# A change to a kernel

A Trainium2 kernel in raw Bass. Each change is traced through the code before it is run; then its result is given, and at the end why.

## The inputs

From the reference program:

~~~python
D_MODEL = 1024
BATCH = 1
SEQ = 256
DEPTH = 2
GRID_W = 64
MEM_LEN = 256
HEAD_DIM = 64
DA_HEADS = 4
DA_VDIM = 2 * HEAD_DIM
DA_QK = DA_HEADS * 2 * HEAD_DIM
DA_V = DA_HEADS * DA_VDIM
Q_BLOCK = 128
NA_HEADS = 8
NA_W = NA_HEADS * HEAD_DIM
NA_WIN_ROWS = 8
NA_WIN_COLS = 16
NA_QCOLS = 16
NA_KCOLS = 32
SC_W = 512
SC_K = 3
N_BRANCH = 3
BRANCH_W = 512
IN_SPLITS = (DA_QK, DA_QK, DA_V, NA_W, NA_W, NA_W, SC_W, SC_W, SC_W, N_BRANCH * D_MODEL)
IN_COLS = 7680
XA_HEADS = 4
XA_DIM = D_MODEL // XA_HEADS
D_FF = 2816
FFN_K = 3
ROPE_THETA = 10000.0
LN_EPS = 1e-5
D_MIX = D_MODEL
GLA_HEADS = 4
GLA_DK = 64
GLA_DV = 128
GLA_QK = GLA_HEADS * GLA_DK
GLA_WIDTH = GLA_HEADS * GLA_DV
GLA_LOWRANK = 16
GLA_TAU = 16.0
GLA_CHUNK = 64
SSD_HEADS = 8
SSD_HEADDIM = 64
SSD_WIDTH = SSD_HEADS * SSD_HEADDIM
SSD_GROUPS = 2
SSD_STATE = 64
SSD_BC = SSD_GROUPS * SSD_STATE
SSD_CONV = 4
SSD_CONV_DIM = SSD_WIDTH + 2 * SSD_BC
SSD_CHUNK = 128
D_FF_2 = 3584
N_EXPERTS = 8
TOP_K = 2
EPS = 1e-6
def setup_inputs(seed=0):
    out = dict(first_inputs(seed))
    for name, value in second_inputs(seed + 1).items():
        if name != "x":
            out[name + "_2"] = value
    return out
def setup_inputs(seed=0):
    import zlib
    import numpy as np
    out = dict(_drawn_inputs(seed))
    spreads = {}
    factors = {'lam_q1': 3.766,
     'lam_q2': 4.191,
     'lam_k2': 5.825,
     'subln_g': 8.0,
     'rpb': 8.0,
     'ffn_conv_b': 7.385,
     'norm1_w_2': 3.745,
     'gla_a_b_2': 5.076,
     'gla_norm_w_2': 8.0,
     'conv_b_2': 6.269,
     'ssd_norm_w_2': 26.762,
     'norm2_w_2': 3.473,
     'final_norm_w_2': 23.072,
     'd_skip_2': 30.057}
    for name, (base, spread) in spreads.items():
        noise = np.random.default_rng([zlib.crc32(name.encode()), seed]).standard_normal(out[name].shape)
        drawn = base * np.exp(spread * noise) if base else spread * noise
        out[name] = __import__('jax').numpy.asarray(drawn.astype(out[name].dtype))
    for name, factor in factors.items():
        out[name] = (out[name] * factor).astype(out[name].dtype)
    return out
~~~

## The kernel

This version passes the check below. Parts that the changes do not touch are left out, as marked.

~~~python
import math
from contextlib import ExitStack, contextmanager
import numpy as np
import concourse.bass as bass
from concourse import mybir
F32 = mybir.dt.float32
F32R = mybir.dt.float32r
ALU = mybir.AluOpType
ACT = mybir.ActivationFunctionType
AX = mybir.AxisListType
P = 128
TOK = 256
D = 1024
KD = D // P
DEPTH = 2
ALPHA = (2.0 * DEPTH) ** 0.25
SLOTS = 9
CH = 2048
# ... lines 19 to 21 left out
EC = 896
ETILES = EC // P
# ... lines 24 to 35 left out
NARROW = 40
POOL_LOW = range(3, 14)
DT_AT = 32
class Follow:
    def __init__(self, eng, own, given=()):
        self.eng, self.own, self.last = eng, own, own
        self.here, self.followed = {s.name: 1 for s in given}, set()
    def now(self, sem):
        return self.here.get(sem.name, 0)
    def bump(self, sem, by=1):
        self.followed.add(sem.name)
        self.here[sem.name] = self.here.get(sem.name, 0) + by
    def next(self, sem, by=1):
        self.bump(sem, by)
        return self.now(sem)
    def count(self, sem):
        self.last = sem if sem is not None else self.own
        self.bump(self.last)
        return self.last
    @contextmanager
    def trip(self, per):
        start = dict(self.here)
        yield
        wrong = {s: self.here.get(s, 0) - start.get(s, 0) for s in set(self.here) | set(per)
                 if s in self.followed and per.get(s, 0) != self.here.get(s, 0) - start.get(s, 0)}
        if wrong:
            BAD.append((per, wrong))
        for s in set(per) - self.followed:
# ... lines 64 to 70 stand in the diff
B_ALL = B_SN + 4
LAYER1 = {
# ... lines 73 to 117 left out
def program(nc, io):
    w_in, w_branch, w_mix, xa_q, xa_kv, xa_o, ffn_in, ffn_out = (
        io[n] for n in ("w_in", "w_branch", "w_mix_out", "xa_q", "xa_kv", "xa_o", "ffn_w_in", "ffn_w_out"))
    with ExitStack() as ctx:
# ... lines 122 to 125 left out
        def sem(name):
            return ctx.enter_context(nc.semaphore(name))
        def tiles(ap, k):
            return ap.rearrange("p (k t) -> p k t", k=k)
# ... lines 130 to 137 left out
        merged = tiles(work[:, CH:2 * CH], KD)
        bias = work[:, 0:3072].rearrange("p (h j c) -> p h j c", h=8, j=6)
        memT = sb("memT", KD, TOK)
        kb = sb("kb", 4, TOK)
# ... lines 142 to 145 left out
        scores = sb("scores", 2, 512)
        probs = sb("probs", 2, 512)
        const = sb("const", C_ALL)
# ... lines 149 to 151 left out
        par2 = [par[:, l * B_ALL:(l + 1) * B_ALL] for l in range(DEPTH)]
# ... lines 153 to 172 left out
        with ExitStack() as loads:
            with ExitStack() as twin:
                xs = [in_scope(twin, n, KD, TOK, dt=F32R) for n in ("xs_hi", "xs_lo")]
# ... lines 176 to 185 left out
            with ExitStack() as mixer:
                qa, ka, qb, gb, gc, hc = (in_scope(mixer, n, 4, TOK) for n in ("qa", "ka", "qb", "gb", "gc", "hc"))
# ... lines 188 to 205 left out
        ident = const[:, C_ID:C_ID + P]
# ... lines 207 to 209 left out
        eps1, eps2, one = (const[:, c:c + 1] for c in (C_EPS1, C_EPS2, C_ONE))
        banks = ctx.enter_context(nc.psum_tensor("bank", [P, 8, 512], F32))
        bank = [banks[:, b, :] for b in range(8)]
        alr = scores[:, 1, 0:TOK]
# ... lines 214 to 216 left out
        ktok = [hc[:, 2 * m:2 * m + 2, :] for m in range(2)]
        att = flat[:, 4096:5120].rearrange("p (a h t) -> p a h t", a=2, h=4)
        spare = [[qhalf[a][m][:, :, :].rearrange("p k t -> p (k t)") for m in range(2)] for a in range(2)]
        states = spare[0][0][:, 0:768].rearrange("p (n j v) -> p n j v", n=3, j=2)
        cmg, btok, state = tiles(spare[0][1][:, 0:512], 2), spare[0][1][:, 512:640], spare[1][0][:, 0:512]
# ... lines 222 to 227 stand in the diff
        logit, best, placef, pair = small[:, 0:16], small[:, 16:32], small[:, 32:48], small[:, 48:56]
        htok = work[:, CH:2 * CH].rearrange("p (t d) -> p t d", t=2)
        ye = memT[:, 4:8, :].rearrange("p k t -> p (k t)")
        select, weigh = (tiles(kb[:, i, :], 2) for i in range(2))
        esilu, eact = flat[:, 0:EC], flat[:, 1024:1024 + EC]
        both = tiles(banks[:, 6:8, :].rearrange("p b c -> p (b c)")[:, 0:EC], ETILES)
        back = kb[:, 2, :]
        slots = const[:, C_IOTA:C_IOTA + P]
        w_loaded = [sem(f"w_loaded{s}") for s in range(6)]
        w_used = [sem(f"w_used{s}") for s in range(6)]
        bank_full = [sem(f"bank_full{b}") for b in range(8)]
        bank_free = [sem(f"bank_free{b}") for b in range(8)]
        tensor_step, vector_step, scalar_step, pool_step = (sem(n + "_step") for n in ("tensor", "vector", "scalar", "pool"))
        inputs_in, mem_in, par_in, bias_in, par2_in = (sem(n) for n in ("inputs_in", "mem_in", "par_in", "bias_in", "par2_in"))
# ... lines 242 to 256 left out
        mod_scaled, folded, mods_full, mods_taken = sem("mod_scaled"), sem("folded"), sem("mods_full"), sem("mods_taken")
# ... lines 258 to 260 left out
        product_ready, act_hi_ready = ([sem(f"{n}{i}") for i in range(2)] for n in ("product_ready", "act_hi_ready"))
        part_hi, part_done, gate_silu, turn_ready, turned, eact_hi_ready, eact_ready = (sem(n) for n in (
            "part_hi", "part_done", "gate_silu", "turn_ready", "turned", "eact_hi_ready", "eact_ready"))
# ... lines 264 to 271 stand in the diff
            "conv_in", "conv_silu", "dt_ln", "dta_ready", "seg_ready", "seg_exp", "ssd_in", "state_in"))
        back_full, back_free, result_full, result_free, part_taken = (sem(n) for n in (
# ... lines 274 to 278 left out
        free = w_used + bank_free + [result_free, down_done]
# ... lines 280 to 339 left out
        def _(sp):
# ... lines 341 to 345 left out
            def load(pieces, s, loaded=w_loaded, apart=None):
# ... lines 347 to 352 left out
                dst = tiles(ring(s)[:, 0:k * n], k)
# ... lines 354 to 380 left out
            for l in range(DEPTH):
# ... lines 382 to 392 left out
                else:
                    sp.dma_start(router_w[:, :, :], kpn(io["router_w_2"][0])).then_inc(router_in, 16)
                    def experts():
                        for e in range(EXPERTS):
                            for c, (kind, step, i) in enumerate(PARTS):
                                if kind == "down":
                                    part = kpn(wd[0, e, step * EC:(step + 1) * EC, :])[:, 2 * i:min(2 * i + 2, ETILES), :]
                                else:
                                    part = kpn((wg if kind == "gate" else wu)[0, e])[:, 2 * i:2 * i + 2, step * EC:(step + 1) * EC]
# ... lines 402 to 407 left out
        def _(pool):
# ... lines 409 to 419 left out
            pool.wait_ge(windows_out, 16 * DEPTH)
# ... lines 421 to 426 left out
            for l in range(DEPTH):
                with f.trip(LAYERS[l]):
# ... lines 429 to 431 left out
                    pool.dma_start(par[:, :], io["par1"][l]).then_inc(par_in, 16)
                    for side in range(2):
                        for h in range(8):
# ... lines 435 to 437 left out
                            pool.dma_start(bias[64 * side:64 * side + 64, h], src).then_inc(bias_in, 16)
                    pool.wait_ge(mean_ready, f.now(mean_ready) + 2)
                    f.bump(mean_ready, 3)
# ... lines 441 to 443 left out
            f.bump(x_ready)
# ... lines 445 to 450 stand in the diff
                pool.wait_ge(chunk_hi, count + 1)
                pool.wait_ge(chunk_lo, count)
                pool.tensor_tensor(ring_low[:, at, 0:n], ring(at)[:, 0:n], high[:, 0:n].bitcast(F32), ALU.subtract).then_inc(chunk_lo, 1)
# ... lines 454 to 460 left out
            def experts():
                for e in range(EXPERTS):
                    for c, (kind, step, i) in enumerate(PARTS):
# ... lines 464 to 466 left out
                        if c % 4 == 3:
                            pool.wait_ge(part_hi, f.now(part_hi))
                            pool.tensor_tensor(ew_lo[:, h, 0:n], ring(c % 6)[:, 0:n], ew_hi[:, h, 0:n].bitcast(F32),
                                               ALU.subtract).then_inc(w_used[c % 6], 1)
# ... lines 471 to 474 left out
            for q in range(4):
                pool.wait_ge(answer_ready, q + 1)
                pool.dma_start(kpn(io["out"])[:, 2 * q:2 * q + 2, :], yT[:, 2 * q:2 * q + 2, :]).then_inc(out_done, 16)
            pool.wait_ge(out_done, 64)
        @block.tensor
        def _(pe):
            f = Follow(pe, tensor_step, free)
            spent = []
            def mm(out, lhsT, rhs, start, stop, done=None, **kw):
                ins = nc.tensor.matmul(out, lhsT, rhs, start=start, stop=stop, **kw)
                if done is not None:
                    ins.then_inc(f.count(done), 1)
                elif spent:
                    ins.then_inc(f.count(w_used[spent.pop()]), 1)
            def open_bank(b):
                pe.wait_ge(bank_free[b], f.now(bank_free[b]))
                f.bump(bank_free[b])
# ... lines 492 to 500 left out
            def three(b, i, x, k=KD, turned=False, order=None, before=None, mixer=False):
                count, at, high = mixer_place(l, i)[0:3] if mixer else (CHUNKS * l + i, SLOT_OF[i % 4], highs[i % 3])
                pe.wait_ge(chunk_lo, count + 1)
                open_bank(b)
                wh, wl = tiles(high[:, 0:k * CW], k), tiles(ring_low[:, at, 0:k * CW], k)
                order = order or [(p, t, j) for j in range(2) for t in range(k) for p in range(3)]
                released = max(n for n, (p, t, j) in enumerate(order) if p < 2)
                for n, (p, t, j) in enumerate(order):
                    if before is not None:
                        before(p, t, j)
                    w, y, cols, out = wl if p == 2 else wh, x[p == 1], slice(j * P, (j + 1) * P), bank[b][:, j * TOK:(j + 1) * TOK]
                    lhsT, rhs = (y[:, t, cols], w[:, t, :]) if turned else (w[:, t, cols], y[:, t, :])
                    if n == released:
                        nc.tensor.matmul(out, lhsT, rhs, start=False, stop=False, skip_group_check=True).then_inc(chunk_done, 1)
                    else:
                        end = n == len(order) - 1
                        mm(out, lhsT, rhs, n == 0, end, bank_full[b] if end else None, skip_group_check=True)
                spent.append(at)
# ... lines 519 to 541 left out
            def modulation(at, folds, first, full=False):
                for n in folds:
                    for j in range(2):
                        ins = nc.tensor.matmul(bank[at][:, 2 * (n - first) + j:2 * (n - first) + j + 1], fold(n)[:, j * P:(j + 1) * P], one,
# ... lines 546 to 548 left out
            def taken(b):
                pe.wait_ge(bank_free[b], f.now(bank_free[b]))
# ... lines 551 to 786 left out
            for l in range(DEPTH):
                if l == 0:
                    pe.wait_ge(mods_taken, DEPTH)
                    norm_var((4, 6))
                else:
                    modulation(3, range(29, 33), 24)
                    norm_var((0, 2), (0, 8), lambda: modulation(3, range(33, 36), 24, True))
                    pe.wait_ge(mods_taken, DEPTH + 2)
                three_normed(0, 0, mixer=True)
                for b in (1, 2):
                    three(b, b, xs, mixer=True)
                narrow(3)
                three(0, 4, xs, mixer=True)
                pe.wait_ge(rows_ready, l + 1)
# ... lines 801 to 814 stand in the diff
                    mm(bank[5][:, 8 * c:8 * c + 8], tri, dta[:, c, :], True, True)
                mm(bank[5][:, 16:24], ones[:, :], dta[:, 0, :], True, True, bank_full[5])
                for q in range(4):
                    open_bank(q)
                    for i in range(4):
# ... lines 820 to 825 stand in the diff
                    open_bank(2 + t)
                    for j in range(4):
                        ins = nc.tensor.transpose(bank[2 + t][:, j * P:(j + 1) * P], qb[:, j, t * P:(t + 1) * P], ident)
                    ins.then_inc(f.count(bank_full[2 + t]), 1)
                open_bank(1)
                nc.tensor.transpose(bank[1][:, 0:P], ka[:, 0, 0:P], ident).then_inc(f.count(bank_full[1]), 1)
                pe.wait_ge(gla_in, f.next(gla_in))
                open_bank(0)
                for t in range(2):
                    for j in range(2):
                        ins = nc.tensor.transpose(bank[0][:, (2 * t + j) * P:(2 * t + j + 1) * P], ktail[:, j, t * P:(t + 1) * P], ident)
                ins.then_inc(f.count(bank_full[0]), 1)
# ... lines 838 to 843 left out
                open_bank(1)
                for c in range(2):
                    for g in range(2):
                        mm(bank[1][:, (2 * c + g) * P:(2 * c + g + 1) * P], ka[:, 0, c * P:(c + 1) * P], cmg[:, g, c * P:(c + 1) * P],
                           True, True, bank_full[1] if (c, g) == (1, 1) else None)
# ... lines 849 to 856 stand in the diff
                        for m in range(2):
                            h = 2 * j + m
# ... lines 859 to 861 left out
                open_bank(2)
                mm(bank[2][:, :], btok, xw, True, True, bank_full[2])
                three(7, 9, xs, mixer=True)
                taken(5)
# ... lines 866 to 878 left out
                for j in range(2):
                    open_bank(2 + j)
                    for i in range(2):
                        for m in range(2):
                            h = 4 * j + 2 * i + m
                            for c in range(2):
                                out = bank[2 + j][64 * m:64 * m + 64, i * TOK + c * P:i * TOK + (c + 1) * P]
                                mm(out, vb[:, c, h * 64:h * 64 + 64], seg[:, c, h, :], True, c == 0, skip_group_check=True)
# ... lines 887 to 893 stand in the diff
                           normed_sum if (h, t) == (3, 1) else None)
                pe.wait_ge(normed_sq, f.next(normed_sq))
                taken(2)
                for t in range(2):
                    for j in range(4):
                        mm(bank[2][:, t:t + 1], hc[:, j, t * P:(t + 1) * P], ones[:, 0:1], j == 0, j == 3,
# ... lines 900 to 946 left out
                else:
# ... lines 948 to 956 left out
                    for q in range(4):
                        open_bank(4 + q)
                        for i in range(4):
                            ins = nc.tensor.transpose(bank[4 + q][:, i * P:(i + 1) * P],
# ... lines 961 to 977 left out
                    def part(c, k, n):
# ... lines 979 to 990 left out
                    def turn():
                        pe.wait_ge(turn_ready, f.next(turn_ready))
                        for j in range(ETILES):
                            ins = nc.tensor.transpose(both[:, j, :], eact[:, j * P:(j + 1) * P], ident)
# ... lines 995 to 1060 left out
        def _(dve):
# ... lines 1062 to 1064 left out
            def pairs(b):
                return tiles(bank[b][:, :], 2)
            def take(b, dst, src=None):
                dve.wait_ge(bank_full[b], f.next(bank_full[b]))
                v.tensor_copy(dst, pairs(b) if src is None else src).then_inc(f.count(bank_free[b]), 1)
# ... lines 1070 to 1158 left out
            for l in range(DEPTH):
                with f.trip(LAYERS[l]):
# ... lines 1161 to 1308 left out
                    for h in range(4):
                        b, part = 2 + h % 2, slice(2 * h, 2 * h + 2)
# ... lines 1311 to 1326 left out
                    def form(p, i):
# ... lines 1328 to 1339 left out
                        for j in range(2):
                            v.scalar_tensor_tensor(conva[:, p, j, 0:TOK - 1], g[:, j, 1:TOK], ffp[:, 4 * j + 2:4 * j + 3],
                                                   conva[:, p, j, 0:TOK - 1], ALU.mult, ALU.add).then_inc(f.count(conv_ready[p] if j else vector_step), 1)
# ... lines 1343 to 1359 left out
                    if l + 1 < DEPTH:
                        normed(yT, par[:, A_LNG + 16:A_LNG + 24], par[:, A_LNB + 16:A_LNB + 24], xs, behind_inverse)
                    else:
                        normed(yT, par[:, A_LNG + 16:A_LNG + 24], covered=behind_inverse)
            def rms_gain(l, which, done=None):
                v.scalar_tensor_tensor(gain[:, :], mods[:, l, 24 * which + 8:24 * which + 16], 1.0,
                                       par2[l][:, 8 * which:8 * which + 8], ALU.add, ALU.mult).then_inc(f.count(done), 1)
            def add_gated(l, which, n, b, done):
                for i in range(2):
# ... lines 1369 to 1375 stand in the diff
            with_bias(0, 2, 0, 48)
            for l in range(DEPTH):
                p2 = par2[l]
# ... lines 1379 to 1384 left out
                    rms_gain(1, 0)
                    dve.wait_ge(f.last, f.now(f.last))
# ... lines 1387 to 1450 stand in the diff
                    else:
                        cum = cumr[:, q * 512:(q + 1) * 512]
                        take(q, cum, bank[q][:, :])
                        dve.wait_ge(f.last, f.now(f.last))
                    for i in range(4):
                        c, h = q // 2, 4 * (q % 2) + i
                        v.scalar_tensor_tensor(seg[:, c, h, :], cum[:, i * P:(i + 1) * P], cumt[:, 8 * c + h:8 * c + h + 1],
                                               const[:, C_BAN:C_BAN + P], ALU.subtract, ALU.add).then_inc(
                                                   f.count(seg_ready if (q, i) == (3, 3) else bank_free[q] if q < 2 and i == 3 else vector_step), 1)
                dve.wait_ge(cum_exp, f.next(cum_exp))
                grow2, shrink, tail = tiles(probs[:, 1, :], 2), tiles(scores[:, 0, :], 2), tiles(scores[:, 1, :], 2)
                qs = tiles(probs[:, 0, :], 2)
                v.scalar_tensor_tensor(qs, qa[:, 0:2, :], 0.125, grow2, ALU.mult, ALU.mult).then_inc(f.count(vector_step), 1)
                v.tensor_tensor(ke, qa[:, 2:4, :], shrink, ALU.mult).then_inc(f.count(vector_step), 1)
# ... lines 1465 to 1467 left out
                v.tensor_tensor(ktail, qa[:, 2:4, :], tail, ALU.mult).then_inc(f.count(gla_in), 1)
                for t in range(2):
                    dve.wait_ge(bank_full[2 + t], f.next(bank_full[2 + t]))
                    v.tensor_tensor(tiles(vb[:, t, :], 8), tiles(bank[2 + t][:, :], 8),
                                    dt[:, 8 * t:8 * t + 8].rearrange("p (h o) -> p h o", o=1).broadcast_to([P, 8, 64]), ALU.mult).then_inc(f.count(bank_free[2 + t]), 1)
                take(1, btok, bank[1][:, 0:P])
                dve.wait_ge(bank_full[0], f.next(bank_full[0]))
                for m in range(2):
                    v.tensor_scalar(ktok[m], pairs(0), half[m], None, ALU.mult).then_inc(f.count(bank_free[0] if m else vector_step), 1)
                allow = const[:, C_DIAG:C_DIAG + P].bitcast(mybir.dt.uint32)
                for a in range(2):
                    dve.wait_ge(bank_full[2 + a], f.next(bank_full[2 + a]))
                    v.copy_predicated(att[:, a, :, :], spread(allow, 4), tiles(bank[2 + a][:, :], 4)).then_inc(f.count(bank_free[2 + a]), 1)
# ... lines 1481 to 1484 left out
                for c in range(2):
                    for g in range(2):
                        s = seg[:, c, 4 * g:4 * g + 4, :]
                        v.tensor_tensor(s, s, spread(bank[1][:, (2 * c + g) * P:(2 * c + g + 1) * P], 4), ALU.mult).then_inc(f.count(bank_free[1] if (c, g) == (1, 1) else vector_step), 1)
# ... lines 1489 to 1492 left out
                for j in range(2):
                    dve.wait_ge(bank_full[4 + j], f.next(bank_full[4 + j]))
                    for n in range(3):
                        new = bank[4 + j][:, n * P:(n + 1) * P]
                        if n == 0:
                            ins = v.tensor_copy(states[:, 0, j, :], new)
                        else:
                            at = j * TOK + n * 64 + 63
                            ins = v.scalar_tensor_tensor(states[:, n, j, :], states[:, n - 1, j, :], probs[:, 1, at:at + 1], new, ALU.mult, ALU.add)
                        ins.then_inc(f.count(bank_free[4 + j] if n == 2 else vector_step), 1)
                        dve.wait_ge(f.last, f.now(f.last))
# ... lines 1504 to 1512 stand in the diff
                        t = 2 * j + i
                        v.scalar_tensor_tensor(merged[:, 4 + t, :], qb[:, t, :], p2[:, B_DS + t:B_DS + t + 1], pairs(2 + j)[:, i, :],
                                               ALU.mult, ALU.add).then_inc(f.count(bank_free[2 + j] if i else vector_step), 1)
                dve.wait_ge(f.last, f.now(f.last))
                dve.wait_ge(gates_in, f.next(gates_in))
                v.tensor_tensor(merged[:, 4:8, :], merged[:, 4:8, :], gc[:, :, :], ALU.mult).then_inc(f.count(vector_step), 1)
                dve.wait_ge(f.last, f.now(f.last))
                v.tensor_tensor(hc[:, :, :], merged[:, 4:8, :], merged[:, 4:8, :], ALU.mult).then_inc(f.count(normed_sq), 1)
# ... lines 1521 to 1523 left out
                for j in range(2):
                    dve.wait_ge(bank_full[4 + j], f.next(bank_full[4 + j]))
                    v.scalar_tensor_tensor(merged[:, 2 * j:2 * j + 2, :], merged[:, 2 * j:2 * j + 2, :], p2[:, B_GN:B_GN + 1], pairs(4 + j),
                                           ALU.mult, ALU.mult).then_inc(f.count(bank_free[4 + j]), 1)
                dve.wait_ge(bank_full[3], f.next(bank_full[3]))
                for j in range(4):
                    ins = v.scalar_tensor_tensor(merged[:, 4 + j, :], merged[:, 4 + j, :], p2[:, B_SN + j:B_SN + j + 1], bank[3][:, 0:TOK],
                                                 ALU.mult, ALU.mult)
                ins.then_inc(f.count(merged_ready), 1)
                dve.wait_ge(f.last, f.now(f.last))
                def out_low(t):
                    dve.wait_ge(src_hi, 12 * DEPTH + 2 * l + (1 if t else 2))
                    hi, lo = (out_hi, out_lo) if t else (xs[0][:, 0:4, :], xs[1][:, 0:4, :])
                    v.tensor_tensor(lo[:, :, :], merged[:, t:t + 4, :], hi[:, :, :].bitcast(F32), ALU.subtract).then_inc(src_lo, 1)
# ... lines 1538 to 1674 left out
        def _(eng):
            f = Follow(eng, scalar_step, free)
            a = nc.scalar
            def take(b, dst, src=None):
                eng.wait_ge(bank_full[b], f.next(bank_full[b]))
                a.copy(dst, tiles(bank[b][:, :], 2) if src is None else src).then_inc(f.count(bank_free[b]), 1)
# ... lines 1681 to 1693 left out
            def mixer_high(l, i):
                count, at, high, n = mixer_place(l, i)
                loads[at] += 32 if i == 3 else 16
                eng.wait_ge(w_loaded[at], loads[at])
                if i >= 3:
                    eng.wait_ge(chunk_done, count - 2)
                elif l:
                    eng.wait_ge(*((folded, 48), (down_done, 33), (ffn_summed, 9))[i])
                else:
                    eng.wait_ge(*((folded, 24), (down_done, 20), (ffn_summed, 5))[i])
                a.copy(high[:, 0:n], ring(at)[:, 0:n]).then_inc(chunk_hi, 1)
# ... lines 1705 to 1780 left out
            for l in range(DEPTH):
                with f.trip(LAYERS[l]):
# ... lines 1783 to 1790 left out
                    for u in range(18):
                        if u < 16:
                            exps(u)
                        for k in fills(u):
                            b, i, c = 6 + k % 2, k % 2, 6 + k
                            if k < 2:
                                eng.wait_ge(bank_full[b], f.next(bank_full[b]))
                                for m in range(2):
                                    a.activation(qhalf[1][m][:, 2 * i:2 * i + 2, :], tiles(bank[b][:, :], 2), ACT.Copy,
                                                 scale=half[m]).then_inc(f.count(bank_free[b] if m else scalar_step), 1)
# ... lines 1801 to 1829 left out
                    def mix_high(n):
                        part = slice(2 * n, 2 * n + 2)
# ... lines 1832 to 1900 left out
            f.bump(x_ready, -1)
            for l in range(DEPTH):
                if l == 0:
                    norm(eps2, xT, x_ready, False, same=True)
# ... lines 1905 to 1920 stand in the diff
                a.activation(scores[:, 0, :], scores[:, 0, :], ACT.Exp, scale=-1.0).then_inc(f.count(scalar_step), 1)
                eng.wait_ge(f.last, f.now(f.last))
                a.activation(dtabs, dtabs, ACT.Ln, bias=one).then_inc(f.count(dt_ln), 1)
                a.activation(scores[:, 0, :], scores[:, 0, :], ACT.Ln, bias=one).then_inc(f.count(decay_ln), 1)
                a.preload_act_table(ACT.Exp)
                mixer_high(l, 8)
# ... lines 1927 to 1943 stand in the diff
                a.preload_act_table(ACT.Silu)
                a.activation(gc[:, :, :], gc[:, :, :], ACT.Silu).then_inc(f.count(gates_in), 1)
                take(6, gb[:, 0:2, :])
                eng.wait_ge(f.last, f.now(f.last))
                a.activation(gb[:, 0:2, :], gb[:, 0:2, :], ACT.Silu).then_inc(f.count(gates_in), 1)
                mixer_high(l, 13)
                a.preload_act_table(ACT.Sqrt)
                eng.wait_ge(normed_sum, f.next(normed_sum))
                a.activation(std[:, 4:12], bank[4][:, 0:8], ACT.Sqrt, bias=eps2, scale=1.0 * D // P).then_inc(f.count(normed_std), 1)
                eng.wait_ge(normed_sum, f.next(normed_sum))
                a.activation(std[:, 12:14], bank[2][:, 0:2], ACT.Sqrt, bias=eps2, scale=2.0).then_inc(f.count(normed_std), 1)
                a.preload_act_table(ACT.Silu)
                eng.wait_ge(merged_ready, 2 * l + 1)
                a.copy(out_hi[:, :, :], merged[:, 4:8, :]).then_inc(src_hi, 1)
# ... lines 1958 to 1962 left out
                a.copy(xs[0][:, 0:4, :], merged[:, 0:4, :]).then_inc(src_hi, 1)
# ... lines 1964 to 2025 left out
def constants():
# ... lines 2027 to 2037 left out
    j, i = np.arange(P)[:, None], np.arange(P)[None, :]
    c[:, C_TRI:C_TRI + P] = j <= i
    c[:, C_BAN:C_BAN + P] = np.where(j <= i, 0.0, NEG)
    c[:, C_DIAG:C_DIAG + P] = (j <= i) & (j // 64 == i // 64)
    q, k = np.arange(64)[:, None], np.arange(64)[None, :]
    start = np.clip(q - 8, 0, 48)
    c[:, C_WIN:C_WIN + 64] = np.tile(np.where((k >= start) & (k < start + 16), 0.0, NEG), (2, 1))
    for m in range(2):
# ... lines 2046 to 2051 stand in the diff
    return np.moveaxis(v.reshape(-1, P), 0, 1)
def rows(vector):
    return np.broadcast_to(np.asarray(vector).reshape(1, -1), (P, np.asarray(vector).size))
BIG = ["w_in", "w_branch", "w_mix_out", "xa_q", "xa_kv", "xa_o", "ffn_w_in", "ffn_w_out", "ada_w_2", "w_in_2", "gla_a_w_2",
       "w_out_2", "ffn_w_gate_2", "ffn_w_up_2", "ffn_w_down_2", "router_w_2", "moe_w_gate_2", "moe_w_up_2", "moe_w_down_2"]
def layout(i):
# ... lines 2058 to 2063 stand in the diff
    par1 = np.zeros((DEPTH, P, A_ALL), np.float32)
    par2 = np.zeros((DEPTH, P, B_ALL), np.float32)
    for l in range(DEPTH):
        init = 0.8 - 0.6 * math.exp(-0.3 * l)
        taps = np.concatenate([np.asarray(i["ffn_conv_w"])[l], np.asarray(i["ffn_conv_b"])[l][None]], axis=0)
        par1[l, :, A_LNG:A_LNG + 24] = columns(np.asarray(i["ln_g"])[l])
        par1[l, :, A_LNB:A_LNB + 24] = columns(np.asarray(i["ln_b"])[l])
        par1[l, :, A_SUB:A_SUB + 1] = columns(np.asarray(i["subln_g"])[l])
        par1[l, :, A_SCW:A_SCW + 12] = columns(np.asarray(i["sc_conv_w"])[l])
# ... lines 2073 to 2077 left out
        for at, value in ((B_N1, columns(np.asarray(i["norm1_w_2"])[l])), (B_N2, columns(np.asarray(i["norm2_w_2"])[l])),
                          (B_ADA, columns(np.asarray(i["ada_b_2"])[l])), (B_AB, columns(np.asarray(i["gla_a_b_2"])[l])),
                          (B_GN, columns(np.asarray(i["gla_norm_w_2"])[l])), (B_CW, columns(np.asarray(i["conv_w_2"])[l])),
                          (B_CB, columns(np.asarray(i["conv_b_2"])[l])), (B_DTB, rows(np.asarray(i["dt_bias_2"])[l])),
                          (B_ALOG, rows(np.asarray(i["a_log_2"])[l])),
                          (B_DS, columns(np.repeat(np.asarray(i["d_skip_2"])[l], 64))),
# ... lines 2084 to 2090 left out
def kernel(**inputs):
# ... lines 2092 to 2094 left out
    arrays = layout(inputs)
    io = {n: nc.dram_tensor(f"in_{n}", a.shape, F32, kind="ExternalInput").ap() for n, a in arrays.items()}
    io["out"] = nc.dram_tensor("outT", (D, TOK), F32, kind="ExternalOutput").ap()
    io["windows"] = nc.dram_tensor("windows", (DEPTH, 64, 8, 7, 127), F32, kind="Internal").ap()
# ... lines 2099 to 2101 left out
~~~

## The check

Each version is built for the chip and then run in the instruction-level simulator with its race detector on. The run must end, and the outputs must be finite and agree with the reference within bounds. A version can fail by a data race, a semaphore race, a deadlock, NaN or inf, wrong values, a read of memory that it has not written, or a refusal by the build. The simulator fills memory that was never written with NaN and refuses most reads of bytes that still belong to an earlier tile.

## Change 1, to the kernel above

~~~diff
--- before.py
+++ after.py
@@ -64,7 +64,8 @@
             self.here[s] = start.get(s, 0) + per[s]
 C_ID, C_ROT, C_COS, C_SIN, C_TRI, C_BAN, C_DIAG, C_WIN, C_HALF, C_EPS1, C_EPS2, C_ONE, C_IOTA = (
     0, 128, 256, 512, 768, 896, 1024, 1152, 1216, 1218, 1219, 1220, 1221)
-C_ALL = C_IOTA + P
+C_LIVE = C_IOTA + P
+C_ALL = C_LIVE + 1
 A_LNG, A_LNB, A_SUB, A_SCW, A_FF, A_LAM0, A_LAM1, A_LAMV = 0, 24, 48, 49, 61, 149, 150, 151
 A_ALL = A_LAMV + 256
 B_N1, B_N2, B_ADA, B_AB, B_GN, B_CW, B_CB, B_DTB, B_ALOG, B_DS, B_SN = 0, 8, 16, 64, 66, 67, 91, 97, 105, 113, 117
@@ -222,6 +223,7 @@
         osq = memT[:, 4:8, :]
         cme = memT[:, 0:4, :].rearrange("p k t -> p (k t)").rearrange("p (h t) -> p h t", h=8)
         cumr, ecum = flat[:, 0:CH], flat[:, 5120:6144]
+        zt = ka[:, 2:4, :]
         seg = flat[:, CH:2 * CH].rearrange("p (c h t) -> p c h t", c=2, h=8)
         xw = kb[:, 0:2, :].rearrange("p k t -> p (k t)")
         dtraw, dtabs, dt, aexp, wtail = (small[:, c:c + n] for c, n in ((0, 16), (16, 16), (32, 16), (48, 8), (56, 8)))
@@ -264,8 +266,8 @@
         gather_full, gather_hi, gather_free = sem("gather_full"), sem("gather_hi"), sem("gather_free")
         ffn_summed, out_done = sem("ffn_summed"), sem("out_done")
         rows_ready, router_in = sem("rows_ready"), sem("router_in")
-        alr_ready, decay_in, decay_ln, cum_ready, cum_exp, gla_in = (sem(n) for n in (
-            "alr_ready", "decay_in", "decay_ln", "cum_ready", "cum_exp", "gla_in"))
+        conv_raw, decay_in, decay_ln, decay_out, cum_ready, cum_exp, gla_in = (sem(n) for n in (
+            "conv_raw", "decay_in", "decay_ln", "decay_out", "cum_ready", "cum_exp", "gla_in"))
         normed_sq, normed_sum, normed_std, normed_inv, dt_in, gates_in = (sem(n) for n in (
             "normed_sq", "normed_sum", "normed_std", "normed_inv", "dt_in", "gates_in"))
         conv_in, conv_silu, dt_ln, dta_ready, seg_ready, seg_exp, ssd_in, state_in = (sem(n) for n in (
@@ -445,6 +447,7 @@
             for l in range(DEPTH):
                 pool.dma_start(par2[l], io["par2"][l]).then_inc(par2_in, 16)
                 pool.dma_start(kb[0:16, 2 + l, :], io["gla_a_w_2"][l]).then_inc(par2_in, 16)
+                pool.dma_start(kb[16:17, 2 + l, :], io["gla_a_b_2"][l]).then_inc(par2_in, 16)
             pool.dma_start(eln[:, 0:8], io["fin"]).then_inc(par2_in, 16)
             def mixer_low(l, i):
                 count, at, high, n = mixer_place(l, i)
@@ -801,14 +804,13 @@
                 for j in range(2):
                     mm(bank[3][:, TOK + 8 * j:TOK + 8 * j + 8], alr[DT_AT:NARROW, j * P:(j + 1) * P], ident[DT_AT:NARROW, DT_AT:NARROW],
                        True, True, bank_full[3] if j else None)
-                three(1, 5, xs, mixer=True)
                 open_bank(2)
-                for j in range(2):
-                    mm(bank[2][:, j * TOK:(j + 1) * TOK], kb[0:16, 2 + l, j * P:(j + 1) * P], alr[0:16, :], True, True,
-                       bank_full[2] if j else None)
-                three(6, 6, xs, turned=True, mixer=True)
+                for t in range(2):
+                    mm(bank[2][:, t * TOK:(t + 1) * TOK], alr[0:17, t * P:(t + 1) * P], kb[0:17, 2 + l, :], True, True,
+                       bank_full[2] if t else None)
                 if l:
                     modulation(4, range(36, 48), 24, True)
+                three(1, 5, xs, mixer=True)
                 pe.wait_ge(dta_ready, f.next(dta_ready))
                 open_bank(5)
                 for c in range(2):
@@ -820,6 +822,15 @@
                         c, h = q // 2, 4 * (q % 2) + i
                         mm(bank[q][:, i * P:(i + 1) * P], dta[:, c, h:h + 1].to_broadcast([P, P]), tri, True, True,
                            bank_full[q] if i == 3 else None)
+                pe.wait_ge(decay_out, f.next(decay_out))
+                open_bank(4)
+                if l:
+                    pe.wait_ge(mods_taken, 5)
+                for j in range(2):
+                    for t in range(2):
+                        mm(bank[4][:, j * TOK + t * P:j * TOK + (t + 1) * P], zt[:, t, j * P:(j + 1) * P], const[:, C_DIAG:C_DIAG + P],
+                           True, True, bank_full[4] if j and t else None)
+                three(6, 6, xs, turned=True, mixer=True)
                 three(7, 7, xs, turned=True, mixer=True)
                 pe.wait_ge(conv_silu, f.next(conv_silu))
                 for t in range(2):
@@ -849,8 +860,6 @@
                 three(6, 8, xs, mixer=True)
                 taken(0)
                 taken(7)
-                if l:
-                    pe.wait_ge(mods_taken, 5)
                 for j in range(2):
                     open_bank(4 + j)
                     for n in range(3):
@@ -887,7 +896,8 @@
                             mm(out, state[:, h * 64:h * 64 + 64], cme[:, h, :], False, True,
                                bank_full[2 + j] if (i, m) == (1, 1) else None, skip_group_check=True)
                 three(6, 10, xs, mixer=True)
-                pe.wait_ge(normed_sq, f.next(normed_sq))
+                taken(0)
+                taken(1)
                 for h in range(4):
                     for t in range(2):
                         mm(bank[4][:, 2 * h + t:2 * h + t + 1], osq[:, h, t * P:(t + 1) * P], ones[:, 0:1], True, True,
@@ -1369,7 +1379,7 @@
                     k = 2 * n + i
                     v.scalar_tensor_tensor(xT[:, k, :], pairs(b)[:, i, :], mods[:, l, 24 * which + 16 + k:24 * which + 17 + k],
                                            xT[:, k, :], ALU.mult, ALU.add).then_inc(f.count(done if i else vector_step), 1)
-            dve.wait_ge(par2_in, f.next(par2_in, 80))
+            dve.wait_ge(par2_in, f.next(par2_in, 112))
             def with_bias(l, n, at, end):
                 dve.wait_ge(mods_taken, n)
                 v.tensor_tensor(mods[:, l, at:end], mods[:, l, at:end], par2[l][:, B_ADA + at:B_ADA + end], ALU.add).then_inc(f.count(vector_step), 1)
@@ -1387,64 +1397,56 @@
                 if l == 0:
                     rms_gain(0, 0)
                 normed(xT, gain, mods[:, l, 0:8], xs, late_gain if l else None)
-                for c, dst in enumerate([hc[:, 0:2, :], hc[:, 2:4, :], kb[:, 0:2, :]]):
-                    take(c, dst)
-                dve.wait_ge(f.last, f.now(f.last))
+                v.memset(att, 0.0).then_inc(f.count(vector_step), 1)
                 raw = [hc[:, j, :] for j in range(4)] + [kb[:, j, :] for j in range(2)]
                 dst = [qb[:, j, :] for j in range(4)] + [ka[:, j, :] for j in range(2)]
-                for tap in (3, 2, 1, 0):
-                    s = 3 - tap
-                    for j in range(6):
-                        w = p2[:, B_CW + 6 * tap + j:B_CW + 6 * tap + j + 1]
-                        if s == 0:
-                            ins = v.tensor_scalar(dst[j], raw[j], w, p2[:, B_CB + j:B_CB + j + 1], ALU.mult, ALU.add)
-                        else:
-                            ins = v.scalar_tensor_tensor(dst[j][:, s:TOK], raw[j][:, 0:TOK - s], w, dst[j][:, s:TOK], ALU.mult, ALU.add)
-                    ins.then_inc(f.count(conv_in if tap == 0 else vector_step), 1)
-                    if tap == 3:
-                        dve.wait_ge(bank_full[3], f.next(bank_full[3]))
-                        v.tensor_copy(alr[0:NARROW, :], bank[3][0:NARROW, 0:TOK]).then_inc(rows_ready, 1)
-                    dve.wait_ge(f.last, f.now(f.last))
+                for c in range(3):
+                    f.bump(bank_full[c])
+                    f.bump(bank_free[c])
+                    dve.wait_ge(conv_raw, f.next(conv_raw))
+                    for tap in (2, 1, 0):
+                        back_by = 3 - tap
+                        for j in (2 * c, 2 * c + 1):
+                            w = p2[:, B_CW + 6 * tap + j:B_CW + 6 * tap + j + 1]
+                            ins = v.scalar_tensor_tensor(dst[j][:, back_by:TOK], raw[j][:, 0:TOK - back_by], w, dst[j][:, back_by:TOK],
+                                                         ALU.mult, ALU.add)
+                        ins.then_inc(f.count(conv_in if (c, tap) == (2, 0) else vector_step), 1)
+                        if tap:
+                            dve.wait_ge(f.last, f.now(f.last))
+                dve.wait_ge(bank_full[3], f.next(bank_full[3]))
+                v.tensor_scalar(alr[0:NARROW, :], bank[3][0:NARROW, 0:TOK], const[0:NARROW, C_LIVE:C_LIVE + 1], ident[0:NARROW, 16:17],
+                                ALU.mult, ALU.add).then_inc(rows_ready, 1)
                 dve.wait_ge(bank_full[3], f.next(bank_full[3]))
                 v.tensor_tensor(tiles(dtraw, 2), tiles(bank[3][:, TOK:TOK + 16], 2), spread(p2[:, B_DTB:B_DTB + 8], 2), ALU.add).then_inc(f.count(bank_free[3]), 1)
                 dve.wait_ge(f.last, f.now(f.last))
                 v.scalar_tensor_tensor(dtabs, dtraw, -1.0, dtraw, ALU.mult, ALU.max).then_inc(f.count(dt_in), 1)
-                for c in range(2):
-                    take(c, qa[:, 2 * c:2 * c + 2, :])
-                dve.wait_ge(bank_full[2], f.next(bank_full[2]))
-                z = ka[:, 2:4, :]
+                take(2, zt)
+                dve.wait_ge(f.last, f.now(f.last))
+                v.scalar_tensor_tensor(tiles(scores[:, 0, :], 2), zt, -1.0, zt, ALU.mult, ALU.max).then_inc(f.count(decay_in), 1)
+                take(0, qa[:, 0:2, :])
                 if l:
                     mods_take(4, 1, 24, 24, 4)
                     with_bias(1, 5, 24, 48)
-                for j in range(2):
-                    v.tensor_scalar(z[:, j, :], pairs(2)[:, j, :], p2[:, B_AB + j:B_AB + j + 1], None, ALU.add).then_inc(f.count(bank_free[2] if j else vector_step), 1)
-                dve.wait_ge(f.last, f.now(f.last))
-                v.scalar_tensor_tensor(tiles(scores[:, 0, :], 2), z, -1.0, z, ALU.mult, ALU.max).then_inc(f.count(decay_in), 1)
                 dve.wait_ge(dt_ln, f.next(dt_ln))
                 v.scalar_tensor_tensor(dt, dtraw, 0.0, dtabs, ALU.max, ALU.add).then_inc(f.count(vector_step), 1)
                 dve.wait_ge(f.last, f.now(f.last))
                 v.scalar_tensor_tensor(dta[:, :, :], tiles(dt, 2), -1.0, spread(aexp, 2), ALU.mult, ALU.mult).then_inc(f.count(dta_ready), 1)
                 dve.wait_ge(decay_ln, f.next(decay_ln))
-                v.scalar_tensor_tensor(z, z, 0.0, tiles(scores[:, 0, :], 2), ALU.min, ALU.subtract).then_inc(f.count(vector_step), 1)
-                dve.wait_ge(f.last, f.now(f.last))
-                v.tensor_scalar(z, z, 1.0 / 16, None, ALU.mult).then_inc(f.count(vector_step), 1)
-                dve.wait_ge(f.last, f.now(f.last))
-                run = probs[:, 0, :].rearrange("p (n c) -> p n c", c=64)
-                zc = z.rearrange("p j (n c) -> p (j n) c", c=64)
-                for n in range(8):
-                    ins = v.tensor_tensor_scan(run[:, n, :], one.to_broadcast([P, 64]), zc[:, n, :], 0.0, ALU.mult, ALU.add)
-                ins.then_inc(f.count(vector_step), 1)
-                dve.wait_ge(f.last, f.now(f.last))
-                v.tensor_tensor(scores[:, 1, :].rearrange("p (n c) -> p n c", c=64), run[:, :, 63:64].broadcast_to([P, 8, 64]), run,
-                                ALU.subtract).then_inc(f.count(cum_ready), 1)
+                v.scalar_tensor_tensor(zt, zt, 0.0, tiles(scores[:, 0, :], 2), ALU.min, ALU.subtract).then_inc(f.count(decay_out), 1)
+                take(1, qa[:, 2:4, :])
                 dve.wait_ge(conv_silu, f.next(conv_silu))
                 for g in range(2):
                     v.tensor_scalar(cmg[:, g, :], ka[:, 1, :], half[g], None, ALU.mult).then_inc(f.count(ssd_in if g else vector_step), 1)
-                v.memset(att, 0.0).then_inc(f.count(vector_step), 1)
                 take(5, cumt[:, :], bank[5][:, 0:24])
                 dve.wait_ge(f.last, f.now(f.last))
                 v.scalar_tensor_tensor(wtail, cumt[:, 16:24], float(D), cumt[:, 0:8], ALU.mult, ALU.subtract).then_inc(f.count(vector_step), 1)
                 for q in range(4):
+                    if q == 2:
+                        run = probs[:, 0, :].rearrange("p (n c) -> p n c", c=64)
+                        take(4, probs[:, 0, :], bank[4])
+                        dve.wait_ge(f.last, f.now(f.last))
+                        v.tensor_tensor(scores[:, 1, :].rearrange("p (n c) -> p n c", c=64), run[:, :, 63:64].broadcast_to([P, 8, 64]), run,
+                                        ALU.subtract).then_inc(f.count(cum_ready), 1)
                     if q < 2:
                         dve.wait_ge(bank_full[q], f.next(bank_full[q]))
                         cum = bank[q]
@@ -1504,9 +1506,8 @@
                 take(2, state, bank[2][:, :])
                 grown(1, pair_ready)
                 for j in range(2):
-                    take(j, merged[:, 2 * j:2 * j + 2, :])
-                dve.wait_ge(f.last, f.now(f.last))
-                v.tensor_tensor(osq, merged[:, 0:4, :], merged[:, 0:4, :], ALU.mult).then_inc(f.count(normed_sq), 1)
+                    f.bump(bank_full[j])
+                    f.bump(bank_free[j])
                 for j in range(2):
                     dve.wait_ge(bank_full[2 + j], f.next(bank_full[2 + j]))
                     for i in range(2):
@@ -1905,16 +1906,32 @@
                 else:
                     norm(eps2, xT, added, True, (0, 2))
                 biased(xs[0], mods[:, l, 0:8], x_hi_ready, x_hi_ready)
-                for i in range(3, 7):
-                    mixer_high(l, i)
+                def conv_first(c):
+                    dst, raw = ((qb, hc), (qb, hc), (ka, kb))[c]
+                    at = 2 * (c % 2)
+                    eng.wait_ge(bank_full[c], f.next(bank_full[c]))
+                    a.copy(raw[:, at:at + 2, :], tiles(bank[c][:, :], 2))
+                    for i in range(2):
+                        w = B_CW + 18 + 2 * c + i
+                        ins = a.activation(dst[:, at + i, :], bank[c][:, i * TOK:(i + 1) * TOK], ACT.Identity,
+                                           bias=par2[l][:, B_CB + 2 * c + i:B_CB + 2 * c + i + 1], scale=par2[l][:, w:w + 1])
+                        ins.then_inc(conv_raw if i else bank_free[c], 1)
+                for c in range(3):
+                    if c < 2:
+                        mixer_high(l, 3 + c)
+                    conv_first(c)
+                mixer_high(l, 5)
+                mixer_high(l, 6)
+                for b, n in ((0, 3), (1, 4), (2, 7)):
+                    f.bump(bank_full[b], n)
                 eng.wait_ge(conv_in, f.next(conv_in))
                 a.activation(qb[:, :, :], qb[:, :, :], ACT.Silu).then_inc(f.count(scalar_step), 1)
                 a.activation(ka[:, 0:2, :], ka[:, 0:2, :], ACT.Silu).then_inc(f.count(conv_silu), 1)
                 a.activation(aexp, par2[l][:, B_ALOG:B_ALOG + 8], ACT.Exp).then_inc(f.count(scalar_step), 1)
                 mixer_high(l, 7)
-                for b, n in ((4, 2), (5, 3)):
-                    f.bump(bank_full[b], n)
-                    f.bump(bank_free[b], n)
+                for b in (4, 5):
+                    f.bump(bank_full[b], 3)
+                    f.bump(bank_free[b], 3)
                 eng.wait_ge(dt_in, f.next(dt_in))
                 a.activation(dtabs, dtabs, ACT.Exp, scale=-1.0).then_inc(f.count(scalar_step), 1)
                 eng.wait_ge(decay_in, f.next(decay_in))
@@ -1927,17 +1944,22 @@
                 take(6, va[:, :, 0:CW])
                 mixer_high(l, 9)
                 eng.wait_ge(cum_ready, f.next(cum_ready))
-                a.activation(probs[:, 1, :], probs[:, 0, :], ACT.Exp).then_inc(f.count(scalar_step), 1)
-                a.activation(scores[:, 0, :], probs[:, 0, :], ACT.Exp, scale=-1.0).then_inc(f.count(scalar_step), 1)
-                a.activation(scores[:, 1, :], scores[:, 1, :], ACT.Exp).then_inc(f.count(cum_exp), 1)
+                a.activation(probs[:, 1, :], probs[:, 0, :], ACT.Exp, scale=1.0 / 16).then_inc(f.count(scalar_step), 1)
+                a.activation(scores[:, 0, :], probs[:, 0, :], ACT.Exp, scale=-1.0 / 16).then_inc(f.count(scalar_step), 1)
+                a.activation(scores[:, 1, :], scores[:, 1, :], ACT.Exp, scale=1.0 / 16).then_inc(f.count(cum_exp), 1)
                 eng.wait_ge(seg_ready, f.next(seg_ready))
                 a.activation(flat[:, CH:2 * CH], flat[:, CH:2 * CH], ACT.Exp).then_inc(f.count(scalar_step), 1)
                 a.activation(ecum, cumr[:, 1024:2048], ACT.Exp).then_inc(f.count(scalar_step), 1)
                 a.activation(wtail, wtail, ACT.Exp).then_inc(f.count(seg_exp), 1)
                 take(7, va[:, :, CW:2 * CW])
                 mixer_high(l, 10)
+                mixer_high(l, 11)
+                for j in range(2):
+                    eng.wait_ge(bank_full[j], f.next(bank_full[j]))
+                    a.copy(merged[:, 2 * j:2 * j + 2, :], tiles(bank[j][:, :], 2))
+                    a.activation(osq[:, 2 * j:2 * j + 2, :], tiles(bank[j][:, :], 2), ACT.Square).then_inc(bank_free[j], 1)
+                    f.bump(bank_full[j])
                 take(6, gc[:, 0:2, :])
-                mixer_high(l, 11)
                 take(7, gc[:, 2:4, :])
                 mixer_high(l, 12)
                 eng.wait_ge(f.last, f.now(f.last))
@@ -2046,6 +2068,7 @@
         c[64 * m:64 * m + 64, C_HALF + m] = 1.0
     c[:, C_EPS1], c[:, C_EPS2], c[:, C_ONE] = 1e-5, 1e-6, 1.0
     c[:, C_IOTA:C_IOTA + P] = np.arange(1, P + 1)
+    c[:, C_LIVE] = np.arange(P) // 16 != 1
     return c
 def columns(vector):
     v = np.asarray(vector)
@@ -2058,6 +2081,7 @@
     arrays = {n: np.ascontiguousarray(i[n]) for n in BIG}
     arrays["xT"] = np.ascontiguousarray(np.asarray(i["x"])[0].T)
     arrays["memT"] = np.ascontiguousarray(np.asarray(i["mem"])[0].T)
+    arrays["gla_a_b_2"] = np.asarray(i["gla_a_b_2"]).reshape(DEPTH, 1, -1)
     arrays["const"] = constants()
     arrays["eln"] = np.concatenate([columns(i["emb_ln_g"]), columns(i["emb_ln_b"]), columns(i["c_2"])], axis=1)
     arrays["fin"] = np.ascontiguousarray(columns(i["final_norm_w_2"]))
~~~

### Trace

1. The hunks, in order.
 - Constants: `C_LIVE` = 1349, `C_ALL` = 1350.
 - `zt = ka[:, 2:4, :]`.
 - Semaphores: `alr_ready` goes; `conv_raw` and `decay_out` arrive.
 - Pool: two DMAs put `gla_a_b_2` into `kb[16:17, 2 + l, :]`.
 - PE: the decay logits come out token-major in bank 2 with K = 17; `three(1, 5)` and `three(6, 6)` move; a cumulative matmul fills bank 4; the `mods_taken` 5 wait moves up; `taken(0)`/`taken(1)` replace one `normed_sq` wait.
 - DVE: `par2_in` 112; the tap-3 convolution, scan and osq square leave; the att memset moves up; alr gets a row of ones; `take(4, ...)` is added.
 - ACT: `conv_first`, merged and osq writes, exps scaled by 1/16, changed bumps.
 - Host: the `C_LIVE` column and the reshaped bias.

2. Const and DMA. The row grows from 5396 to 5400 bytes, so space is no concern. The par2_in increments are 2 + 2 + 2 + 1 = 7 DMAs of 16, which is 112. The bias source `[l]` of (DEPTH, 1, 256) is [1, 256], equal to `kb[16:17, 2 + l, :]`. ACT and PE read these bytes only behind DVE work that follows the 112 wait: normed, xs and bank_full for ACT, `rows_ready` for PE.

3. Is row 16 of alr really one? `tensor_scalar` computes bank3 × C_LIVE + ident[:, 16]. Partition 16 has `C_LIVE` 0 (16 // 16 == 1) and ident 1. Zero times NaN would be NaN, so bank 3 rows 16 to 31 must be finite. The body of narrow and the load of its unused columns are left out; the former code copied the same 40 rows. Rows 0 to 15 and 32 to 39 are multiplied by 1, and ident[:, 16] adds 0 to them. Both pointer scalars are F32, so they share one dtype, as the Trainium skill requires for two in one instruction.

4. Decay mathematics. `lhsT` alr[0:17, 128 tokens] with `rhs` kb[0:17, 256] gives [128, 256] at bank 2 columns t*256: logits plus bias. zt becomes min(z, 0) − ln(1 + exp(−|z|)). Bank 4 block (j, t) is zt[:, t, j-block].T @ C_DIAG, and C_DIAG is 1 where row ≤ column inside the same 64-chunk. This is the inclusive cumulative sum, channel-major, at j*256 + t*128. The old 1/16 reappears in all three exps. Four single start/stop matmuls in disjoint columns need no accumulation.

5. conv_first releases the bank early: `ins.then_inc(conv_raw if i else bank_free[c], 1)` increments bank_free on i = 0, while i = 1 still has to read columns 256:512. Can PE overwrite them?
 - Bank 0: the next write is `three(0, 4)`, behind `chunk_lo` of chunk 4. Pool makes that after `chunk_hi`, from `mixer_high(l, 4)`, which ACT issues after all of conv_first(0). The Trainium skill gives ACT as strict FIFO, and the increment fires on completion.
 - Bank 1: `three(1, 5)` needs mixer_high(5), issued after conv_first(2).
 - Bank 2: the logits follow `rows_ready`, which DVE gives after its third `conv_raw` wait.
 All three are covered by another chain, those of banks 0 and 1 resting on ACT's order.

6. Convolution. Tap 3 uses weights at B_CW + 18 + j and bias B_CB + j, on dst j = 2c + i. DVE then adds taps 2, 1, 0 with shifts 1, 2, 3. Trip c = 0 touches j 0, 1 in qb; c = 1 touches 2, 3; c = 2 touches ka 0, 1 with raw in kb 0, 1. A wait on f.last stands between taps. `conv_raw` rides on the last of the four ACT instructions of a trip. `conv_in` is incremented at (2, 0), after all the others on DVE.

7. Deadlock around the start? ACT's mixer_high(3) needs chunk 0 done, mixer_high(4) chunk 1, mixer_high(5) chunk 2, mixer_high(6) the narrow chunk; PE gives all these before `rows_ready`. DVE reaches rows_ready with only bank fills 0 to 3 of those chunks. mixer_high(7) needs chunk 4, issued before PE's rows wait. mixer_high(8) needs chunk 5, which precedes PE's `dta_ready` wait. No cycle appears.

8. The middle. PE fills 5, then 0 to 3, then waits for `decay_out`. DVE issues it after dt_ln and decay_ln, and needs no later PE work. DVE's q = 0, 1 can drain, then take(4) waits for bank 4, filled behind q = 3. `three(6, 6)` follows, and ACT's `take(6, va...)` comes before its cum_ready wait; that take needs only PE to reach chunk 6. In layer 1, `mods_taken` 5 stands before the bank 4 write, and DVE's mods_take precedes decay_out.

9. Counts after the conv fill. Bank 0: qa, q0, ktail make 3, then the merged fill. Bank 1: qa, q1, btok, the C·B product make 4, then merged. ACT bumps 3 and 4 and then takes the next fill. Bank 2: logits, q2, vb, att, state, output make 6 against a bump of 7; banks 0 and 1 also get one extra bump after merged, so one later fill of each in the omitted part is consistent. Bank 4 becomes 3, with the cumulative fill added; bank 5 stays 3.

10. Removed `normed_sq`. PE now waits on bank_free 0 and 1 after ACT's Square, which wrote osq. Did the old wait also protect bank 4, which is written without open_bank? `taken(5)` stands earlier, and DVE drains bank 4 before bank 5 in the states loop. The remaining normed_sq is one increment and one wait per layer. DVE's later scaling of merged goes through bank_full 4 and 5, behind PE's sums.

11. ACT's reordered tail: mixer_high(11) needs chunk 8, issued before the state matmuls. The merged takes come before `take(6, gc...)`; PE's next need of bank 6 is `three(6, 10)`, after the merged fills. `three(7, 9)` needs bank 7, already freed by va. Lines 866 to 878 are left out, but the printed order shows no cycle.

12. Reuse. att occupies flat 4096:5120, apart from seg 2048:4096, cumr 0:2048 and ecum 5120:6144. The early memset follows normed; other aliases of flat are not printed. The write to scores[:, 1] that destroys alr comes after bank 4 is full, hence after PE read alr.

13. Forecast: the version should pass. The riskiest access is the i = 1 read of banks 0 and 1 after bank_free, closed by mixer_high(4) and mixer_high(5) standing later on ACT and gating `pe.wait_ge(chunk_lo, count + 1)`. A race there, or from an unseen alias, is the leading alternative.

Verdict before the run: it passes the check (chance of passing: 77 in 100).

### Result

The version passed the check. It also gave the right result on a Trainium2 chip.

## Why change 1 passed

A near version failed with a data race:

~~~text
PsumBankConflict: PSUM bank conflict (core 0): PE WRITE(bank) and the earlier PE WRITE(bank) both use PSUM bank 2, partitions 0-31, and nothing orders them: the earlier instruction is PE instruction #9411 and engine PE is only synchronized with PE instructions through #9360. PSUM collision: two Tensor Engine matmuls from different row tiles (stationary operands at SBUF partitions 0 and 32, tiling mode 32x128) write the same PSUM bank quadrant (partitions 0-127 and 0-127) without ordering. The PE array runs different row tiles of one tiling mode concurrently; on trn2 this is NRT error 1004 (PSUM_COLLISION) at 4 or more fp32 columns per matmul and silently wrong sums at 1-2 columns.
[cut]
~~~

From that version to this one (the hunks that bear on the fault; 7 others are left out):

~~~diff
--- before.py
+++ after.py
@@ -65,5 +65,6 @@
 C_ID, C_ROT, C_COS, C_SIN, C_TRI, C_BAN, C_DIAG, C_WIN, C_HALF, C_EPS1, C_EPS2, C_ONE, C_IOTA = (
     0, 128, 256, 512, 768, 896, 1024, 1152, 1216, 1218, 1219, 1220, 1221)
-C_ALL = C_IOTA + P
+C_LIVE = C_IOTA + P
+C_ALL = C_LIVE + 1
 A_LNG, A_LNB, A_SUB, A_SCW, A_FF, A_LAM0, A_LAM1, A_LAMV = 0, 24, 48, 49, 61, 149, 150, 151
 A_ALL = A_LAMV + 256
@@ -447,5 +448,5 @@
                 pool.dma_start(par2[l], io["par2"][l]).then_inc(par2_in, 16)
                 pool.dma_start(kb[0:16, 2 + l, :], io["gla_a_w_2"][l]).then_inc(par2_in, 16)
-                pool.dma_start(kb[32:33, 2 + l, :], io["gla_a_b_2"][l]).then_inc(par2_in, 16)
+                pool.dma_start(kb[16:17, 2 + l, :], io["gla_a_b_2"][l]).then_inc(par2_in, 16)
             pool.dma_start(eln[:, 0:8], io["fin"]).then_inc(par2_in, 16)
             def mixer_low(l, i):
@@ -806,7 +807,6 @@
                 open_bank(2)
                 for t in range(2):
-                    part = bank[2][:, t * TOK:(t + 1) * TOK]
-                    mm(part, alr[0:16, t * P:(t + 1) * P], kb[0:16, 2 + l, :], True, False)
-                    mm(part, one[32:33, :].to_broadcast([1, P]), kb[32:33, 2 + l, :], False, True, bank_full[2] if t else None)
+                    mm(bank[2][:, t * TOK:(t + 1) * TOK], alr[0:17, t * P:(t + 1) * P], kb[0:17, 2 + l, :], True, True,
+                       bank_full[2] if t else None)
                 if l:
                     modulation(4, range(36, 48), 24, True)
@@ -1414,5 +1415,6 @@
                             dve.wait_ge(f.last, f.now(f.last))
                 dve.wait_ge(bank_full[3], f.next(bank_full[3]))
-                v.tensor_copy(alr[0:NARROW, :], bank[3][0:NARROW, 0:TOK]).then_inc(rows_ready, 1)
+                v.tensor_scalar(alr[0:NARROW, :], bank[3][0:NARROW, 0:TOK], const[0:NARROW, C_LIVE:C_LIVE + 1], ident[0:NARROW, 16:17],
+                                ALU.mult, ALU.add).then_inc(rows_ready, 1)
                 dve.wait_ge(bank_full[3], f.next(bank_full[3]))
                 v.tensor_tensor(tiles(dtraw, 2), tiles(bank[3][:, TOK:TOK + 16], 2), spread(p2[:, B_DTB:B_DTB + 8], 2), ALU.add).then_inc(f.count(bank_free[3]), 1)
@@ -2068,4 +2069,5 @@
     c[:, C_EPS1], c[:, C_EPS2], c[:, C_ONE] = 1e-5, 1e-6, 1.0
     c[:, C_IOTA:C_IOTA + P] = np.arange(1, P + 1)
+    c[:, C_LIVE] = np.arange(P) // 16 != 1
     return c
 def columns(vector):
~~~

The place that could most easily have broken is the bias added to the decay logits in PSUM bank 2. The rule comes from the message and the Trainium skill on PSUM alike: matmuls from different row tiles of one tiling mode may not write one bank and quadrant unordered.

The near version issued `alr[0:16, ...]` with `kb[0:16, 2 + l, :]`, then `one[32:33, :]` with `kb[32:33, 2 + l, :]`, into the same `part`. Those stationary operands start at partitions 0 and 32, which are the two row tiles the message names on bank 2. PE program order does not separate them.

This version folds the bias into the contraction: one `mm` with `alr[0:17, t * P:(t + 1) * P]` and `kb[0:17, 2 + l, :]`, with both operands starting at partition 0. The bias DMA goes to `kb[16:17, 2 + l, :]`. Row 16 of alr becomes one because `C_LIVE` is 0 there and `ident[0:NARROW, 16:17]` is 1. The dt product still uses `alr[DT_AT:NARROW, ...]` at partition 32, but it writes bank 3.

Bank 2 therefore receives its logits from one row tile. The early `bank_free` in `conv_first` is covered by the later chunks and `rows_ready`.

The trace in hindsight. The forecast was right. Steps 3 and 4 set out the K = 17 product and its row of ones, but never asked which row tiles write bank 2, the hazard of the near version. Step 5 decided the early release of the banks. Step 6 is false in "the last of the four ACT instructions of a trip": `conv_first` issues three, one copy and two activations. The result settles for the simulator the finite rows in step 3; the chip's right result agrees. Step 9's later fills, step 11's lines 866 to 878 and step 12's flat aliases rested on left-out lines.

To carry over. When a bias or extra term is added to a small-K matmul as a second accumulating matmul, check that both stationary operands start in the same row tile if the two are in one tiling mode and write one PSUM bank and quadrant without ordering.
